# A change to a kernel

A Trainium2 kernel in raw Bass for eight cores. Each change is traced through the code before it is run; then its result is given, and at the end why.

## The inputs

From the reference program:

~~~python
D_MODEL = 1024
BATCH = 16
SEQ = 2048
DEPTH = 2
D_FF = ((8 * D_MODEL // 3 + 255) // 256) * 256
D_CONV = D_MODEL // 2
CONV_WIDTH = 31
D_SHORT = D_MODEL // 4
SHORT_WIDTH = 3
D_POOL = D_MODEL // 4
POOL_WINDOWS = (2, 4, 8, 16)
POOL_GROUPS = len(POOL_WINDOWS)
POOL_GROUP_DIM = D_POOL // POOL_GROUPS
N_BRANCH = 3
IN_COLS = 2 * D_CONV + 3 * D_SHORT + D_POOL + N_BRANCH * D_MODEL
EPS = 1e-6
_SPLITS = list(np.cumsum([D_CONV, D_CONV, D_SHORT, D_SHORT, D_SHORT, D_POOL]).tolist())
def setup_inputs(seed: int = 0) -> dict:
    key = jax.random.key(seed)
    ks = jax.random.split(key, 24)
    def dense(k, shape):
        return jax.random.normal(k, shape, jnp.float32) * (shape[-2] ** -0.5)
    def gain(k, shape, s=0.05):
        return 1.0 + s * jax.random.normal(k, shape, jnp.float32)
    def small(k, shape, s=0.02):
        return s * jax.random.normal(k, shape, jnp.float32)
    return {
        "x": jax.random.normal(ks[0], (BATCH, SEQ, D_MODEL), jnp.float32),
        "norm_ffn1_g": gain(ks[1], (DEPTH, D_MODEL)),
        "ffn1_w_gate": dense(ks[2], (DEPTH, D_MODEL, D_FF)),
        "ffn1_w_up": dense(ks[3], (DEPTH, D_MODEL, D_FF)),
        "ffn1_w_down": dense(ks[4], (DEPTH, D_FF, D_MODEL)),
        "norm_mix_g": gain(ks[5], (DEPTH, D_MODEL)),
        "w_in": dense(ks[6], (DEPTH, D_MODEL, IN_COLS)),
        "conv_dw": jax.random.normal(ks[7], (DEPTH, CONV_WIDTH, D_CONV), jnp.float32) * (CONV_WIDTH ** -0.5),
        "conv_b": small(ks[8], (DEPTH, D_CONV)),
        "conv_ln_g": gain(ks[9], (DEPTH, D_CONV)),
        "conv_ln_b": small(ks[10], (DEPTH, D_CONV)),
        "w_pa": dense(ks[11], (DEPTH, D_CONV, D_MODEL)),
        "short_dw": jax.random.normal(ks[12], (DEPTH, SHORT_WIDTH, D_SHORT), jnp.float32) * (SHORT_WIDTH ** -0.5),
        "w_pb": dense(ks[13], (DEPTH, D_SHORT, D_MODEL)),
        "pool_w": dense(ks[14], (DEPTH, POOL_GROUPS, POOL_GROUP_DIM, POOL_GROUP_DIM)),
        "pool_scale": gain(ks[15], (DEPTH, D_POOL), 0.1),
        "w_pc": dense(ks[16], (DEPTH, D_POOL, D_MODEL)),
        "w_o": dense(ks[17], (DEPTH, D_MODEL, D_MODEL)),
        "norm_ffn2_g": gain(ks[18], (DEPTH, D_MODEL)),
        "ffn2_w_gate": dense(ks[19], (DEPTH, D_MODEL, D_FF)),
        "ffn2_w_up": dense(ks[20], (DEPTH, D_MODEL, D_FF)),
        "ffn2_w_down": dense(ks[21], (DEPTH, D_FF, D_MODEL)),
        "final_norm_g": gain(ks[22], (D_MODEL,)),
    }
~~~

## The kernel

This version passes the check below. Parts that the changes do not touch are left out, as marked.

~~~python
import numpy as np
from contextlib import ExitStack
import concourse.bass as bass
import concourse.mybir as mybir
from concourse.bass_utils import run_bass_kernel_spmd
F32 = mybir.dt.float32
F32R = mybir.dt.float32r
BF16 = mybir.dt.bfloat16
ALU = mybir.AluOpType
AF = mybir.ActivationFunctionType
D_MODEL = 1024
BATCH = 16
SEQ = 2048
DEPTH = 2
D_FF = 2816
FC = D_FF // 128
KC = D_MODEL // 128
EPS = 1e-6
N_CORES = 8
TT = 512
NT = 2
T = TT * NT
HALVES = SEQ // T
FFN_GROUPS = [list(range(0, 11)), list(range(11, 22))]
NS = 8
UCOLS = 2048
CW = 31
HA = CW - 1
HU = 16
HB = 2
PL = 168
NP = DEPTH * PL + 8
P_N1, P_NM, P_N2, P_CW, P_CB, P_LG, P_LB, P_SW, P_PS = 0, 8, 16, 24, 148, 152, 156, 160, 166
NCONST = 32
W_IN_ORDER = [14, 15, 4, 0, 5, 1, 6, 2, 7, 3, 10, 12, 8, 11, 13, 9]
def _kxn_block(w, cidx):
    k = w.shape[0] // 128
    blk = w[:, cidx * 128:(cidx + 1) * 128].reshape(k, 128, 128)
    return np.ascontiguousarray(blk.transpose(1, 0, 2)).reshape(128, k * 128)
# ... lines 40 to 43 left out
        which = stage[4]
# ... lines 45 to 54 left out
def unit_rows(depth):
    rows = {}
    for l in range(depth):
        for stage in (("F", 0, 0, l, 1), ("M1", 0, 0, l), ("M2", 0, 0, l), ("F", 0, 0, l, 2)):
            for u in stage_units(stage):
                rows[u] = len(rows)
    return rows
def unit_cols(u):
    return len(u[3]) * 128 if u[0] == "wd" else UCOLS
# ... lines 64 to 97 left out
def build_poolw(inp, depth):
    pw = np.zeros((128, depth, 256), np.float32)
    for l in range(depth):
        for g in range(4):
            c, gg = g // 2, g % 2
            pw[gg * 64:(gg + 1) * 64, l, c * 128 + gg * 64:c * 128 + (gg + 1) * 64] = inp["pool_w"][l][g]
    return pw
def build_params(inp, depth):
    p = np.zeros((128, NP), np.float32)
    def pc(v):
        return np.ascontiguousarray(np.asarray(v, np.float32).reshape(-1, 128).T)
# ... lines 109 to 123 left out
def build_consts():
    c = np.zeros((128, NCONST), np.float32)
    wins = {(0, 0): 2, (0, 1): 4, (1, 0): 8, (1, 1): 16}
    for ch in range(2):
        for hf in range(2):
            w = wins[(ch, hf)]
            for t in range(16):
                c[hf * 64:(hf + 1) * 64, ch * 16 + t] = 1.0 / min(t + 1, w)
    return c
F, M1, M2 = "F", "M1", "M2"
STAGES = [
# ... lines 135 to 142 left out
]
N_ACT = 2 * len(FFN_GROUPS[0])
N_FIRST = 6
N_SLOT = 2 * (N_ACT + NT * KC)
CONV_OPS = 4 * CW
CONV_PRE = 8
def norm_after(stage):
    kind, s, hf, l = stage[:4]
    if kind == M2:
        return ("f2", s, hf, l)
    if stage[4] == 1:
        return ("mx", s, hf, l)
    return ("f1", s, hf, l + 1) if l + 1 < DEPTH else ("fin", s, hf, l)
def norm_of(stage):
    return ("f%d" % stage[4],) + stage[1:4]
def fresh(i):
    nxt = STAGES[i + 1] if i + 1 < len(STAGES) else None
    return norm_of(nxt) if nxt and nxt[0] == F and nxt[3:] == (0, 1) else None
def carried(i):
    if not i:
        return norm_of(STAGES[0])
    return fresh(i - 1) if STAGES[i - 1][0] == M1 else norm_after(STAGES[i - 1])
def carry_at(i):
    return 1 if i else 3
def gate_steps(i, g):
    n = len(FFN_GROUPS[g])
    nfb = N_FIRST if g == 0 and carried(i) == norm_of(STAGES[i]) else 0
    return ([(f, tt) for tt in range(NT) for f in range(nfb)]
            + [(f, tt) for f in range(nfb, n) for tt in range(NT)])
class Behind:
    def __init__(self, m):
        first, last = STAGES.index((M1,) + m), STAGES.index((M2,) + m)
        self.m = m
        self.stages = [i for i in range(first, last) if STAGES[i][0] == F]
        self.slots = N_SLOT * len(self.stages)
        end = self.slots - 1 if len(self.stages) == 1 else 116
        weight = []
        for i in self.stages:
            first = [2.7] * N_ACT
            if carried(i) is not None:
                first[2:4] = [0.0, 0.0]
            weight += first + [1.65] * (NT * KC) + [2.7] * N_ACT
            weight += [1.65] * (KC + 3) + [0.0] * 4 + [1.65]
        total = sum(weight[:end + 1])
        self.cum, t = [], 0.0
        for w in weight:
            t += w
            self.cum.append(min(CONV_OPS, CONV_PRE + round((CONV_OPS - CONV_PRE) * t / total)))
        self.done = [min(n for n in range(self.slots) if self.cum[n] >= (j + 1) * CW) for j in range(4)]
    def slot(self, i, n):
        return self.stages.index(i) * N_SLOT + n
    def conv(self, n):
        return range(self.cum[n - 1] if n else CONV_PRE, self.cum[n])
    def sums(self, n):
        return [j for j in range(1, 4) if self.done[j] + 1 == n]
    def step(self, n):
        return n - self.done[3] - 1
    def inside(self, step):
        return self.done[3] + 1 + step < self.slots
MIXERS = [st[1:4] for st in STAGES if st[0] == M1]
BEHIND = {m: Behind(m) for m in MIXERS}
def behind(i):
    for m in MIXERS:
        if i in BEHIND[m].stages:
            return BEHIND[m]
    return None
LN_SUM, LN_MM, LN_STAT, LN_RSTD, LN_A0, LN_S0, LN_A1, LN_S1 = 0, 3, 4, 5, 7, 8, 8, 9
class Count:
    def __init__(self, sem, known, step=1):
        self.sem, self.known, self.step = sem, known, step
        self.n, self.seen = 0, {}
    def mark(self, *key):
        self.n += self.step
        assert key not in self.seen, key
        self.seen[key] = self.n
        return self.step
    def at(self, *key):
        return self.known[key] if self.known else 1
class Ring:
    def __init__(self, size, known):
        self.size, self.known, self.turn, self.seen = size, known, [], {}
    def take(self, place, name, *key):
        n = len(self.turn)
        self.turn.append((name, key))
        self.seen[place] = n % self.size
        return n % self.size, (self.turn[n - self.size] if n >= self.size else None)
    def of(self, *place):
        return self.known[place] if self.known else 0
SEMS = ("gate up wd stat win lnmm poolmm tgmm ymm wo "
        "sq silu ln rs aga cg u lnsq lnl lnr aact pp tg "
        "const h act xup halo aa cb sbb u_halo s p r conv lnm lnq lnv lnsub lnap ysum tgs mg fin "
        "acc lns lnvs "
        "params consts poolw x0 x1 xs0 xs1").split()
DMA_SEMS = ("params", "consts", "poolw", "x0", "x1", "xs0", "xs1")
def build_program(depth, known=None):
    known = known or {}
    nc = bass.Bass("TRN2", target_bir_lowering=False)
    rows = unit_rows(depth)
    units = [(i, u) for i, st in enumerate(STAGES) for u in stage_units(st)]
    n_tiles = 2 * HALVES
    xT = nc.dram_tensor("xT", [n_tiles, 128, KC, T], F32, kind="ExternalInput").ap()
    wstream = nc.dram_tensor("wstream", [len(rows), 128, UCOLS], F32, kind="ExternalInput").ap()
    poolw_d = nc.dram_tensor("poolw", [128, depth, 256], F32, kind="ExternalInput").ap()
    params_d = nc.dram_tensor("params", [128, NP], F32, kind="ExternalInput").ap()
    consts_d = nc.dram_tensor("consts", [128, NCONST], F32, kind="ExternalInput").ap()
    yT = nc.dram_tensor("yT", [n_tiles, 128, KC, T], F32, kind="ExternalOutput").ap()
    xs_d = nc.dram_tensor("xs", [2, 128, KC, T], F32, kind="Internal").ap()
    es = ExitStack()
    with es:
        def sb(name, shape, dt):
            return es.enter_context(nc.sbuf_tensor(name, shape, dt))
        x = sb("x", [128, KC, T], F32)
        hs = [sb("h%d" % s, [128, KC, T], BF16) for s in range(2)]
        ring = sb("ring", [128, NS, UCOLS], BF16)
        sc = sb("sc", [128, 4, TT], F32)
        acc = sb("acc", [128, TT], F32)
# ... lines 259 to 261 left out
        lnv = sb("lnv", [128, NT, TT], F32)
        params = sb("params_sb", [128, NP], F32)
        consts = sb("consts_sb", [128, NCONST], F32)
        poolw = sb("poolw_sb", [128, depth, 256], BF16)
        cb2 = sb("cb2", [128, depth, 4], F32)
        ones = sb("ones", [128, 128], F32)
        epsc = sb("epsc", [128, 2], F32)
        a_flat = sb("a", [128, 4 * (T + HA)], F32)
        co_v = sb("co", [128, 4, T], F32)
        R3 = sb("R3", [128, 7168], F32)
        a_act = sb("a_act", [128, 4, T], BF16)
        sbb = sb("sbb", [128, 2, T], BF16)
        pp = sb("pp", [128, 2, T], BF16)
        halo_a = sb("halo_a", [128, 2, depth, 4, HA], F32)
        halo_cb = sb("halo_cb", [128, 2, depth, 2, HB], F32)
        halo_u = sb("halo_u", [128, 2, depth, 2, HU], F32)
        ps = es.enter_context(nc.psum_tensor("ps", [128, 8, TT], F32))
        act_v = R3[:, 0:5632].bitcast(BF16).rearrange("p (f t) -> p f t", f=11)
        a_v = a_flat[:, :].rearrange("p (c t) -> p c t", c=4)
        tgs = [v[:, 0:3 * 2 * TT].rearrange("p (i r t) -> p i r t", i=3, r=2) for v in (R3, a_flat)]
        mg_v = R3[:, 3072:7168].bitcast(BF16).rearrange("p (c t) -> p c t", c=KC)
        cb_v = R3[:, 0:2 * (T + HB)].rearrange("p (c t) -> p c t", c=2)
        s_v = R3[:, 2056:2056 + 2 * TT].rearrange("p (r t) -> p r t", r=2)
        r1_v = R3[:, 0:T + HU]
        r2_v = R3[:, 1040:1040 + T + HU]
        u_v = R3[:, 3080:3080 + 2 * (T + HU)].rearrange("p (c t) -> p c t", c=2)
        p_v = R3[:, 5160:5160 + T].bitcast(BF16).rearrange("p (c t) -> p c t", c=2)
        c16_v = R3[:, 6184:6200]
        corr_v = consts[:, 0:32].rearrange("p (c t) -> p c t", c=2)
        cnt = {nm: Count(es.enter_context(nc.semaphore("s_" + nm)), known.get(nm), 16 if nm in DMA_SEMS else 1)
               for nm in SEMS}
        slot_sem = [es.enter_context(nc.semaphore("s_ring%d" % i)) for i in range(NS)]
        banks = Ring(8, known.get("banks"))
        scr = Ring(4, known.get("scr"))
        accrs = Ring(3, known.get("accrs"))
        used = [None] * len(units)
        used_known = known.get("used")
        def tsl(tt):
            return slice(tt * TT, (tt + 1) * TT)
        def col(c):
            return params[:, c:c + 1]
        def tensor_program(e):
            unit = [0]
            seen_h = set()
            def next_unit(i, kind):
                n = unit[0]
                unit[0] = n + 1
                assert units[n][0] == i and units[n][1][0] == kind, (units[n], i, kind)
                return n
            def loaded(n):
                if used[n] is None:
                    e.wait_ge(slot_sem[n % NS], 16 * (n // NS + 1))
                    used[n] = ()
            def wslot(n, c0):
                return ring[:, n % NS, c0:c0 + 128]
            def take(name, *key):
                b, old = banks.take((name,) + key, name, *key)
                if old is not None:
                    e.wait_ge(cnt[old[0]].sem, cnt[old[0]].at(*old[1]))
                return b
            def stat(nk, tt):
                b = take("ln", nk, tt)
                e.wait_ge(cnt["acc"].sem, cnt["acc"].at(nk, tt, KC - 1))
                e.matmul(ps[:, b, :], ones[:, :].bitcast(F32R), accr[:, accrs.of("acc", nk, tt), :].bitcast(F32R),
                         start=True, stop=True).then_inc(cnt["stat"].sem, cnt["stat"].mark(nk, tt))
            def ln_mm(m, tt):
                for name, free in (("lns", "lnm"), ("lnvs", "lnv")):
                    b = take(free, m, tt)
                    e.wait_ge(cnt[name].sem, cnt[name].at(m, tt, 3))
                    e.matmul(ps[:, b, :], ones[:, :].bitcast(F32R),
                             accr[:, accrs.of(name, m, tt), :].bitcast(F32R), start=True,
                             stop=True).then_inc(cnt["lnmm"].sem, cnt["lnmm"].mark(name, m, tt))
            def with_h(s, nk, n, c0, tt, b):
                loaded(n)
                for kc in range(KC):
                    if (nk, tt, kc) not in seen_h:
                        seen_h.add((nk, tt, kc))
                        e.wait_ge(cnt["h"].sem, cnt["h"].at(nk, tt, kc))
                    mm = e.matmul(ps[:, b, :], wslot(n, c0 + kc * 128), hs[s][:, kc, tsl(tt)],
                                  start=(kc == 0), stop=(kc == KC - 1))
                return mm
            def ffn(i, st):
                s = st[1]
                nk, carry, bh = norm_of(st), carried(i), behind(i)
                slot = 0
                for g, grp in enumerate(FFN_GROUPS):
                    gu = [next_unit(i, "gu") for _ in grp]
                    for k, (f, tt) in enumerate(gate_steps(i, g)):
# ... lines 350 to 355 left out
                        used[gu[f]] = ("up", (i, g, f, NT - 1))
                        if g == 0 and k == carry_at(i) and carry is not None:
                            stat(carry, 1)
                        if bh is not None and bh.step(bh.slot(i, slot)) == LN_MM:
# ... lines 360 to 363 left out
                    for tt in range(NT):
                        for d in range(KC):
                            b = take("xup", i, g, tt, d)
                            loaded(wds[d])
                            for f in range(len(grp)):
                                if d == 0:
                                    e.wait_ge(cnt["act"].sem, cnt["act"].at(i, g, f, tt))
                                mm = e.matmul(ps[:, b, :], wslot(wds[d], f * 128),
                                              act_v[:, f, tsl(tt)], start=(f == 0), stop=(f == len(grp) - 1))
                            mm.then_inc(cnt["wd"].sem, cnt["wd"].mark(i, g, tt, d))
                            if g == 1 and tt == 1 and d == 1:
# ... lines 375 to 381 left out
            def mix_in(i, st):
                m, s = st[1:4], st[1]
                nk, carry, new = ("mx",) + st[1:4], carried(i), fresh(i)
                def chunk(n, o, tt, name, *key):
                    b = take(name, *key)
                    mm = with_h(s, nk, n, o * 1024, tt, b)
                    mm.then_inc(cnt["win"].sem, cnt["win"].mark(name, *key))
                    used[n] = ("win", (name,) + key)
# ... lines 390 to 415 left out
                if i == 1:
                    e.wait_ge(cnt["poolw"].sem, cnt["poolw"].at())
                for c in range(2):
                    for tt in range(NT):
                        b = take("pp", m, c, tt)
                        if tt == 0:
                            e.wait_ge(cnt["p"].sem, cnt["p"].at(m, c))
                        e.matmul(ps[:, b, :], poolw[:, st[3], c * 128:(c + 1) * 128], p_v[:, c, tsl(tt)],
                                 start=True, stop=True).then_inc(cnt["poolmm"].sem, cnt["poolmm"].mark(m, c, tt))
            def mix_out(i, st):
                m, s = st[1:4], st[1]
                nk, carry, bh = ("mx",) + st[1:4], carried(i), BEHIND[m]
                na, nb = [None] * KC, [None] * KC
                def gates(j):
# ... lines 430 to 444 left out
                def ys(j):
                    for tt in range(NT):
                        for k, (src, nk_, off) in enumerate(((a_act, 4, 1024), (sbb, 2, 1536), (pp, 2, 1792))):
# ... lines 448 to 452 left out
                            for kc in range(nk_):
                                if j == 0 and k == 0:
                                    e.wait_ge(cnt["aact"].sem, cnt["aact"].at(m, kc, tt))
                                mm = e.matmul(ps[:, b, :], wslot(nb[j], off + kc * 128), src[:, kc, tsl(tt)],
                                              start=(kc == 0), stop=(kc == nk_ - 1))
                            mm.then_inc(cnt["ymm"].sem, cnt["ymm"].mark(m, j, tt, k))
# ... lines 459 to 465 left out
                for tt in range(NT):
                    for d in range(KC):
                        b = take("xup", i, 0, tt, d)
                        loaded(wos[d // 2])
                        for kc in range(KC):
                            if d == 0:
                                e.wait_ge(cnt["mg"].sem, cnt["mg"].at(m, kc, tt))
                            mm = e.matmul(ps[:, b, :], wslot(wos[d // 2], (d % 2) * 1024 + kc * 128),
                                          mg_v[:, kc, tsl(tt)], start=(kc == 0), stop=(kc == KC - 1))
                        mm.then_inc(cnt["wo"].sem, cnt["wo"].mark(i, tt, d))
                        if tt == 1 and d == 1:
                            stat(norm_after(st), 0)
                for k, n in enumerate(wos):
                    used[n] = ("wo", (i, NT - 1, 2 * k + 1))
            e.wait_ge(cnt["const"].sem, cnt["const"].at("ones"))
            stat(norm_of(STAGES[0]), 0)
            for i, st in enumerate(STAGES):
                (ffn if st[0] == F else mix_in if st[0] == M1 else mix_out)(i, st)
            stat(norm_after(STAGES[-1]), 1)
            assert unit[0] == len(units)
        def scalar_program(e):
            def scratch(place, name, *key):
                k, old = scr.take(place, name, *key)
                if old is not None:
                    e.wait_ge(cnt[old[0]].sem, cnt[old[0]].at(*old[1]))
                return k
            def square(nk, tt, c):
                k = scratch(("sq", nk, tt, c), "acc", nk, tt, max(c, 1))
                e.activation(out=sc[:, k, :], in_=x[:, c, tsl(tt)], func=AF.Square).then_inc(
                    cnt["sq"].sem, cnt["sq"].mark(nk, tt, c))
            def squares_of_new(stage, tt):
                i = STAGES.index(stage)
                nm = "x%d" % tt
                for c in range(KC):
                    e.wait_ge(cnt[nm].sem, cnt[nm].at(i, c if i == 0 and tt == 0 else 0))
                    square(norm_of(stage), tt, c)
            def rstd(nk, tt):
                e.wait_ge(cnt["stat"].sem, cnt["stat"].at(nk, tt))
                e.activation(out=rs[:, tt, :], in_=ps[:, banks.of("ln", nk, tt), :], func=AF.Ln, bias=epsc[:, 0:1],
                             scale=1.0 / D_MODEL).then_inc(cnt["ln"].sem, cnt["ln"].mark(nk, tt))
                e.wait_ge(cnt["ln"].sem, cnt["ln"].at(nk, tt))
                e.activation(out=rs[:, tt, :], in_=rs[:, tt, :], func=AF.Exp, scale=-0.5).then_inc(
                    cnt["rs"].sem, cnt["rs"].mark(nk, tt))
            def ln_square(m, j):
                for tt in range(NT):
                    for jj in ((0, 1) if j == 1 else (j,)):
                        e.wait_ge(cnt["conv"].sem, cnt["conv"].at(m, jj, CW - 1))
                        k = scratch(("lnsq", m, tt, jj), "lnvs", m, tt, j)
                        e.activation(out=sc[:, k, :], in_=co_v[:, jj, tsl(tt)], func=AF.Square).then_inc(
                            cnt["lnsq"].sem, cnt["lnsq"].mark(m, tt, jj))
            def ln_rstd(m, tt):
                e.wait_ge(cnt["lnv"].sem, cnt["lnv"].at(m, tt))
                e.activation(out=lnv[:, tt, :], in_=lnv[:, tt, :], func=AF.Ln, bias=epsc[:, 1:2],
                             scale=1.0).then_inc(cnt["lnl"].sem, cnt["lnl"].mark(m, tt))
                e.wait_ge(cnt["lnl"].sem, cnt["lnl"].at(m, tt))
                e.activation(out=lnv[:, tt, :], in_=lnv[:, tt, :], func=AF.Exp, scale=-0.5).then_inc(
                    cnt["lnr"].sem, cnt["lnr"].mark(m, tt))
            def ln_silu(m, tt):
                pb = m[2] * PL
                for j in range(4):
                    e.wait_ge(cnt["lnap"].sem, cnt["lnap"].at(m, j, tt))
                    e.activation(out=a_act[:, j, tsl(tt)], in_=co_v[:, j, tsl(tt)], func=AF.Silu,
                                 bias=col(pb + P_LB + j), scale=col(pb + P_LG + j)).then_inc(
                        cnt["aact"].sem, cnt["aact"].mark(m, j, tt))
            def ln_behind(bh, n):
                for j in bh.sums(n):
                    ln_square(bh.m, j)
                if bh.step(n) == LN_RSTD:
                    ln_rstd(bh.m, 0)
                    ln_rstd(bh.m, 1)
                if bh.step(n) == LN_S0:
                    ln_silu(bh.m, 0)
                if bh.step(n) == LN_S1:
                    ln_silu(bh.m, 1)
            def ffn(i, st):
                nk, carry, bh, nxt = norm_of(st), carried(i), behind(i), norm_after(st)
                slot = 0
                for g, grp in enumerate(FFN_GROUPS):
                    for k, (f, tt) in enumerate(gate_steps(i, g)):
# ... lines 545 to 548 left out
                        if g == 0 and i == 0 and k == 0:
                            squares_of_new(st, 1)
                        if g == 0 and k == carry_at(i) and carry is not None:
                            rstd(carry, 1)
                        if bh is not None:
# ... lines 554 to 565 left out
            def mix_in(i, st):
                m, l = st[1:4], st[3]
                carry, new = carried(i), fresh(i)
                def evac(name, out, func, *key, **kw):
                    e.wait_ge(cnt["win"].sem, cnt["win"].at(name, *key))
                    e.activation(out=out, in_=ps[:, banks.of(name, *key), :], func=func, **kw).then_inc(
                        cnt[name].sem, cnt[name].mark(*key))
                def new_squares(tt, c0, c1):
                    nm = "x%d" % tt
                    e.wait_ge(cnt[nm].sem, cnt[nm].at(i + 1, 0))
                    for c in range(c0, c1):
                        square(new, tt, c)
# ... lines 578 to 599 left out
                for c in range(2):
                    for tt in range(NT):
                        e.wait_ge(cnt["poolmm"].sem, cnt["poolmm"].at(m, c, tt))
                        e.activation(out=pp[:, c, tsl(tt)], in_=ps[:, banks.of("pp", m, c, tt), :], func=AF.Copy,
                                     scale=col(l * PL + P_PS + c)).then_inc(cnt["pp"].sem, cnt["pp"].mark(m, c, tt))
            def mix_out(i, st):
                m = st[1:4]
                carry, bh, nxt = carried(i), BEHIND[m], norm_after(st)
                if not bh.inside(LN_SUM):
                    ln_square(m, 3)
# ... lines 610 to 613 left out
                                e.wait_ge(cnt["conv"].sem, cnt["conv"].at(m, 3, CW - 1))
                            if j > 1:
                                e.wait_ge(cnt["mg"].sem, cnt["mg"].at(m, j - 2, tt))
                            e.wait_ge(cnt["tgmm"].sem, cnt["tgmm"].at(m, j, tt, k))
                            e.activation(out=tgs[j % 2][:, k, tt, :], in_=ps[:, banks.of("tg", m, j, tt, k), :],
                                         func=AF.Tanh, scale=0.5).then_inc(
                                cnt["tg"].sem, cnt["tg"].mark(m, j, tt, k))
                        if j == 1 and tt == 0 and not bh.inside(LN_S0):
                            ln_silu(m, 0)
                        if j == 1 and tt == 1 and not bh.inside(LN_S1):
                            ln_silu(m, 1)
                    if j == 0:
                        if not bh.inside(LN_RSTD):
                            ln_rstd(m, 0)
                            ln_rstd(m, 1)
                        if carry is not None:
                            rstd(carry, 1)
                for tt in range(NT):
                    for d in range(KC):
                        e.wait_ge(cnt["xup"].sem, cnt["xup"].at(i, 0, tt, d))
                        square(nxt, tt, d)
                        if tt == 1 and d == 1:
                            rstd(nxt, 0)
            e.wait_ge(cnt["params"].sem, cnt["params"].at())
            e.wait_ge(cnt["const"].sem, cnt["const"].at("eps"))
            squares_of_new(STAGES[0], 0)
            rstd(norm_of(STAGES[0]), 0)
            for i, st in enumerate(STAGES):
                (ffn if st[0] == F else mix_in if st[0] == M1 else mix_out)(i, st)
            rstd(norm_after(STAGES[-1]), 1)
        def vector_program(e):
            def apply(nk, tt, c0=0, c1=KC):
                name, s, hf, l = nk
                gcol = {"f1": l * PL + P_N1, "mx": l * PL + P_NM, "f2": l * PL + P_N2, "fin": depth * PL}[name]
                e.wait_ge(cnt["rs"].sem, cnt["rs"].at(nk, tt))
                for c in range(c0, c1):
                    if name == "fin":
                        e.scalar_tensor_tensor(out=x[:, c, tsl(tt)], in0=x[:, c, tsl(tt)], scalar=col(gcol + c),
                                               in1=rs[:, tt, :], op0=ALU.mult, op1=ALU.mult).then_inc(
                            cnt["fin"].sem, cnt["fin"].mark(nk, tt, c))
                    else:
                        e.scalar_tensor_tensor(out=hs[s][:, c, tsl(tt)], in0=x[:, c, tsl(tt)], scalar=col(gcol + c),
                                               in1=rs[:, tt, :], op0=ALU.mult, op1=ALU.mult).then_inc(
                            cnt["h"].sem, cnt["h"].mark(nk, tt, c))
            def conv(m, n):
                j, k = n // CW, n % CW
                w = col(m[2] * PL + P_CW + n)
                if k == 0:
                    op = e.tensor_scalar(co_v[:, j, :], a_v[:, j, 0:T], w, cb2[:, m[2], j:j + 1], op0=ALU.mult,
                                         op1=ALU.add)
                else:
                    e.wait_ge(cnt["conv"].sem, cnt["conv"].at(m, j, k - 1))
                    op = e.scalar_tensor_tensor(out=co_v[:, j, :], in0=a_v[:, j, k:k + T], scalar=w,
                                                in1=co_v[:, j, :], op0=ALU.mult, op1=ALU.add)
                op.then_inc(cnt["conv"].sem, cnt["conv"].mark(m, j, k))
# ... lines 669 to 681 left out
            def ln_apply(m, tt):
                e.wait_ge(cnt["lnr"].sem, cnt["lnr"].at(m, tt))
                for j in range(4):
                    e.tensor_tensor(out=co_v[:, j, tsl(tt)], in0=co_v[:, j, tsl(tt)], in1=lnm[:, tt, :],
                                    op=ALU.subtract).then_inc(cnt["lnsub"].sem, cnt["lnsub"].mark(m, j, tt))
                for j in range(4):
                    e.wait_ge(cnt["lnsub"].sem, cnt["lnsub"].at(m, j, tt))
                    e.tensor_tensor(out=co_v[:, j, tsl(tt)], in0=co_v[:, j, tsl(tt)], in1=lnv[:, tt, :],
                                    op=ALU.mult).then_inc(cnt["lnap"].sem, cnt["lnap"].mark(m, j, tt))
            def run_behind(bh, n):
                for c in bh.conv(n):
                    conv(bh.m, c)
                if bh.step(n) == LN_STAT:
                    ln_stat(bh.m, 0)
                    ln_stat(bh.m, 1)
                if bh.step(n) == LN_A0:
                    ln_apply(bh.m, 0)
                if bh.step(n) == LN_A1:
                    ln_apply(bh.m, 1)
            def ffn(i, st):
                nk, carry, bh, nxt = norm_of(st), carried(i), behind(i), norm_after(st)
                slot = 0
                for g, grp in enumerate(FFN_GROUPS):
                    for k, (f, tt) in enumerate(gate_steps(i, g)):
                        e.wait_ge(cnt["silu"].sem, cnt["silu"].at(i, g, f, tt))
                        e.wait_ge(cnt["up"].sem, cnt["up"].at(i, g, f, tt))
                        e.tensor_tensor(out=act_v[:, f, tsl(tt)], in0=sc[:, scr.of("silu", i, g, f, tt), :],
                                        in1=ps[:, banks.of("act", i, g, f, tt), :], op=ALU.mult).then_inc(
                            cnt["act"].sem, cnt["act"].mark(i, g, f, tt))
                        if g == 0 and k == carry_at(i) + 1 and carry is not None:
                            apply(carry, 1, 0, 4)
                        if g == 0 and k == carry_at(i) + 2 and carry is not None:
                            apply(carry, 1, 4, 8)
                        if bh is not None:
                            run_behind(bh, bh.slot(i, slot))
                        slot += 1
                    for tt in range(NT):
                        for d in range(KC):
                            e.wait_ge(cnt["wd"].sem, cnt["wd"].at(i, g, tt, d))
                            e.scalar_tensor_tensor(out=x[:, d, tsl(tt)], in0=ps[:, banks.of("xup", i, g, tt, d), :],
                                                   scalar=0.5, in1=x[:, d, tsl(tt)], op0=ALU.mult,
                                                   op1=ALU.add).then_inc(cnt["xup"].sem, cnt["xup"].mark(i, g, tt, d))
                            if g == 1 and tt == 1 and 3 <= d < 7:
                                apply(nxt, 0, 2 * (d - 3), 2 * (d - 2))
                            if bh is not None:
                                run_behind(bh, bh.slot(i, slot))
                            slot += 1
            def mix_in(i, st):
                m, s, half, l = st[1:4], st[1], st[2], st[3]
                carry, new = carried(i), fresh(i)
                pb = l * PL
                before = [st_ for st_ in STAGES[:i] if st_[0] == M2]
                if before:
                    e.wait_ge(cnt["mg"].sem, cnt["mg"].at(before[-1][1:4], KC - 1, NT - 1))
                for j in range(4):
# ... lines 737 to 748 left out
                def tick(op):
                    op.then_inc(cnt["r"].sem, cnt["r"].mark(m, rn[0]))
                    rn[0] += 1
                def after_tick():
                    e.wait_ge(cnt["r"].sem, cnt["r"].at(m, rn[0] - 1))
                W = T + HU
# ... lines 755 to 796 left out
                def value(j, tt):
                    e.wait_ge(cnt["aga"].sem, cnt["aga"].at(m, j, tt))
                    e.wait_ge(cnt["win"].sem, cnt["win"].at("aa", m, j, tt))
                    e.scalar_tensor_tensor(out=a_v[:, j, HA + tt * TT:HA + (tt + 1) * TT],
                                           in0=sc[:, scr.of("aga", m, j, tt), :], scalar=1.0,
                                           in1=ps[:, banks.of("aa", m, j, tt), :], op0=ALU.add,
                                           op1=ALU.mult).then_inc(cnt["aa"].sem, cnt["aa"].mark(m, j, tt))
                    if tt == NT - 1 and half == 0:
                        e.wait_ge(cnt["aa"].sem, cnt["aa"].at(m, j, tt))
                        e.tensor_copy(halo_a[:, s, l, j, :], a_v[:, j, T:T + HA])
                value(0, 0)
                value(1, 0)
                if carry is not None:
                    apply(carry, 1, 0, 4)
                value(2, 0)
                if carry is not None:
                    apply(carry, 1, 4, 8)
                value(3, 0)
                pool_sums(0, False)
# ... lines 816 to 831 left out
                def product(c, tt):
                    e.wait_ge(cnt["cg"].sem, cnt["cg"].at(m, c, tt))
                    e.wait_ge(cnt["win"].sem, cnt["win"].at("cb", m, c, tt))
                    e.tensor_tensor(out=cb_v[:, c, HB + tt * TT:HB + (tt + 1) * TT], in0=sc[:, scr.of("cg", m, c, tt), :],
                                    in1=ps[:, banks.of("cb", m, c, tt), :], op=ALU.mult).then_inc(
                        cnt["cb"].sem, cnt["cb"].mark(m, c, tt))
                    if tt == NT - 1 and half == 0:
                        e.wait_ge(cnt["cb"].sem, cnt["cb"].at(m, c, tt))
                        e.tensor_copy(halo_cb[:, s, l, c, :], cb_v[:, c, T:T + HB])
# ... lines 841 to 854 left out
                def short_out(c, tt):
                    e.wait_ge(cnt["s"].sem, cnt["s"].at(m, c, tt, 2))
                    e.wait_ge(cnt["win"].sem, cnt["win"].at("sbb", m, c, tt))
                    e.tensor_tensor(out=sbb[:, c, tsl(tt)], in0=s_v[:, tt, :], in1=ps[:, banks.of("sbb", m, c, tt), :],
                                    op=ALU.mult).then_inc(cnt["sbb"].sem, cnt["sbb"].mark(m, c, tt))
                n = 0
                e.wait_ge(cnt["halo"].sem, cnt["halo"].at("a", m, 3))
                for c in range(2):
# ... lines 863 to 866 left out
                    if c == 0 and new is not None:
                        apply(new, 0)
                    for tt in range(NT):
                        short_conv(c, tt)
# ... lines 871 to 874 left out
            def mix_out(i, st):
                m = st[1:4]
                carry, bh, nxt = carried(i), BEHIND[m], norm_after(st)
                if not bh.inside(LN_STAT):
                    ln_stat(m, 0)
# ... lines 880 to 884 left out
                if carry is not None:
                    apply(carry, 1)
                for j in range(KC):
                    tgj = tgs[j % 2]
                    for tt in range(NT):
# ... lines 890 to 900 left out
                        e.wait_ge(cnt["tgs"].sem, cnt["tgs"].at(m, j, tt))
                        e.tensor_tensor(out=mg_v[:, j, tsl(tt)], in0=tgj[:, 0, tt, :], in1=tgj[:, 2, tt, :],
                                        op=ALU.add).then_inc(cnt["mg"].sem, cnt["mg"].mark(m, j, tt))
                for tt in range(NT):
                    nm = "x%d" % tt
                    if i in x_loads:
                        e.wait_ge(cnt[nm].sem, cnt[nm].at(i, 0))
                    for d in range(KC):
                        e.wait_ge(cnt["wo"].sem, cnt["wo"].at(i, tt, d))
                        e.scalar_tensor_tensor(out=x[:, d, tsl(tt)], in0=ps[:, banks.of("xup", i, 0, tt, d), :],
                                               scalar=0.5, in1=x[:, d, tsl(tt)], op0=ALU.mult, op1=ALU.add).then_inc(
                            cnt["xup"].sem, cnt["xup"].mark(i, 0, tt, d))
                        if tt == 1 and d >= 4:
                            apply(nxt, 0, 2 * (d - 4), 2 * (d - 3))
            e.memset(ones[:, :], 1.0).then_inc(cnt["const"].sem, cnt["const"].mark("ones"))
            e.memset(epsc[:, 0:1], EPS).then_inc(cnt["const"].sem, cnt["const"].mark("eps1"))
            e.memset(epsc[:, 1:2], 4.0 * EPS).then_inc(cnt["const"].sem, cnt["const"].mark("eps"))
            e.wait_ge(cnt["params"].sem, cnt["params"].at())
            e.wait_ge(cnt["consts"].sem, cnt["consts"].at())
            for l in range(depth):
                e.tensor_scalar(cb2[:, l, :], params[:, l * PL + P_CB:l * PL + P_CB + 4], 2.0, None,
                                op0=ALU.mult).then_inc(cnt["const"].sem, cnt["const"].mark("cb2", l))
            e.wait_ge(cnt["const"].sem, cnt["const"].at("cb2", depth - 1))
            apply(norm_of(STAGES[0]), 0)
            for i, st in enumerate(STAGES):
                (ffn if st[0] == F else mix_in if st[0] == M1 else mix_out)(i, st)
            apply(norm_after(STAGES[-1]), 1)
        def gpsimd_program(e):
            issued = [0]
            last_sum = [None]
            def issue():
                n = issued[0]
                if n >= len(units):
                    return
                issued[0] = n + 1
                if n >= NS:
                    name, key = used_known[n - NS] if used_known else ("up", (0, 0, 0, 0))
                    e.wait_ge(cnt[name].sem, cnt[name].at(*key))
                cols = unit_cols(units[n][1])
                e.dma_start(out=ring[:, n % NS, 0:cols], in_=wstream[rows[units[n][1]]][:, 0:cols]).then_inc(
                    slot_sem[n % NS], 16)
            def rounded(place, *key):
                k, old = accrs.take(place, *key)
                if old is not None:
                    e.wait_ge(cnt[old[0]].sem, cnt[old[0]].at(*old[1]))
                return accr[:, k, :].bitcast(F32R)
            def add_square(nk, tt, c):
                if c == 0:
                    return
                a = sc[:, scr.of("sq", nk, tt, 0), :] if c == 1 else acc[:, :]
                out = acc[:, :] if c < KC - 1 else rounded(("acc", nk, tt), "stat", nk, tt)
                e.wait_ge(cnt["sq"].sem, cnt["sq"].at(nk, tt, c))
                if last_sum[0] is not None:
                    e.wait_ge(cnt["acc"].sem, cnt["acc"].at(*last_sum[0]))
                e.tensor_tensor(out=out, in0=a, in1=sc[:, scr.of("sq", nk, tt, c), :], op=ALU.add).then_inc(
                    cnt["acc"].sem, cnt["acc"].mark(nk, tt, c))
                last_sum[0] = (nk, tt, c)
            def ln_sums(m, j):
                for tt in range(NT):
                    e.wait_ge(cnt["conv"].sem, cnt["conv"].at(m, j, CW - 1))
                    if j > 1:
                        e.wait_ge(cnt["lns"].sem, cnt["lns"].at(m, tt, j - 1))
                    a = co_v[:, 0, tsl(tt)] if j == 1 else lnm[:, tt, :]
                    out = lnm[:, tt, :] if j < 3 else rounded(("lns", m, tt), "lnmm", "lns", m, tt)
                    e.tensor_tensor(out=out, in0=a, in1=co_v[:, j, tsl(tt)], op=ALU.add).then_inc(
                        cnt["lns"].sem, cnt["lns"].mark(m, tt, j))
                    e.wait_ge(cnt["lnsq"].sem, cnt["lnsq"].at(m, tt, j))
                    if j > 1:
                        e.wait_ge(cnt["lnvs"].sem, cnt["lnvs"].at(m, tt, j - 1))
                    a = sc[:, scr.of("lnsq", m, tt, 0), :] if j == 1 else lnv[:, tt, :]
                    out = lnv[:, tt, :] if j < 3 else rounded(("lnvs", m, tt), "lnmm", "lnvs", m, tt)
                    e.tensor_tensor(out=out, in0=a, in1=sc[:, scr.of("lnsq", m, tt, j), :], op=ALU.add).then_inc(
                        cnt["lnvs"].sem, cnt["lnvs"].mark(m, tt, j))
            def ffn(i, st):
                bh, nxt = behind(i), norm_after(st)
                slot = 0
                for g, grp in enumerate(FFN_GROUPS):
                    for k, (f, tt) in enumerate(gate_steps(i, g)):
                        if tt == NT - 1:
                            issue()
                        if g == 0 and i == 0 and k == 0:
                            for c in range(KC):
                                add_square(norm_of(st), 1, c)
                        if bh is not None:
                            for j in bh.sums(bh.slot(i, slot)):
                                ln_sums(bh.m, j)
                        slot += 1
                    for tt in range(NT):
                        for d in range(KC):
                            if g == 1:
                                add_square(nxt, tt, d)
                            if bh is not None:
                                for j in bh.sums(bh.slot(i, slot)):
                                    ln_sums(bh.m, j)
                            if tt == NT - 1:
                                issue()
                            slot += 1
            def mix_in(i, st):
                new = fresh(i)
                for k in range(8):
                    issue()
                    if new is not None and k < 4:
                        add_square(new, 0, 2 * k)
                        add_square(new, 0, 2 * k + 1)
                    if new is not None and k == 6:
                        for c in range(KC):
                            add_square(new, 1, c)
            def mix_out(i, st):
                m = st[1:4]
                if not BEHIND[m].inside(LN_SUM):
                    ln_sums(m, 3)
                for j in range(KC):
                    issue()
                    issue()
                for tt in range(NT):
                    for d in range(KC):
                        add_square(norm_after(st), tt, d)
                        if tt == NT - 1 and d % 2:
                            issue()
            e.dma_start(out=poolw[:, :, :], in_=poolw_d).then_inc(cnt["poolw"].sem, cnt["poolw"].mark())
            for n in range(NS):
                issue()
            for c in range(KC):
                add_square(norm_of(STAGES[0]), 0, c)
            for i, st in enumerate(STAGES):
                (ffn if st[0] == F else mix_in if st[0] == M1 else mix_out)(i, st)
            assert issued[0] == len(units)
        x_users = [i for i, st in enumerate(STAGES) if st[0] != M1]
        x_moves = [(a, b) for a, b in zip(x_users, x_users[1:]) if STAGES[a][1:3] != STAGES[b][1:3]]
        x_loads = [b for a, b in x_moves]
        def sync_program(e):
            def store(i, tt):
                st = STAGES[i]
                nm = "xs%d" % tt
                nk = norm_after(st)
                if nk[0] == "fin":
                    e.wait_ge(cnt["fin"].sem, cnt["fin"].at(nk, tt, KC - 1))
                    to = yT[st[1] * HALVES + st[2], :, :, tsl(tt)]
                else:
                    e.wait_ge(cnt["xup"].sem, cnt["xup"].at(i, 1, tt, KC - 1))
                    to = xs_d[st[1], :, :, tsl(tt)]
                e.dma_start(out=to, in_=x[:, :, tsl(tt)]).then_inc(cnt[nm].sem, cnt[nm].mark(i))
            def load(i, tt):
                st = STAGES[i]
                nm = "x%d" % tt
                src = xT[st[1] * HALVES + st[2]] if st[0] == F else xs_d[st[1]]
                e.dma_start(out=x[:, :, tsl(tt)], in_=src[:, :, tsl(tt)]).then_inc(cnt[nm].sem, cnt[nm].mark(i, 0))
            for c in range(KC):
                e.dma_start(out=x[:, c, tsl(0)], in_=xT[0, :, c, tsl(0)]).then_inc(cnt["x0"].sem, cnt["x0"].mark(0, c))
            e.dma_start(out=params[:, :], in_=params_d).then_inc(cnt["params"].sem, cnt["params"].mark())
            e.dma_start(out=consts[:, :], in_=consts_d).then_inc(cnt["consts"].sem, cnt["consts"].mark())
            load(0, 1)
            for a, b in x_moves:
                for tt in range(NT):
                    store(a, tt)
                    nk = norm_after(STAGES[a])
                    if nk[0] != "fin":
                        e.wait_ge(cnt["h"].sem, cnt["h"].at(nk, tt, KC - 1))
                    e.wait_ge(cnt["xs%d" % tt].sem, cnt["xs%d" % tt].at(a))
                    load(b, tt)
            for tt in range(NT):
                store(len(STAGES) - 1, tt)
            for tt in range(NT):
                e.wait_ge(cnt["xs%d" % tt].sem, cnt["xs%d" % tt].at(len(STAGES) - 1))
        block = es.enter_context(nc.Block())
        block.tensor(tensor_program)
        block.scalar(scalar_program)
        block.vector(vector_program)
        block.gpsimd(gpsimd_program)
        block.sync(sync_program)
    counts = {nm: c.seen for nm, c in cnt.items()}
    counts["banks"], counts["scr"], counts["accrs"], counts["used"] = banks.seen, scr.seen, accrs.seen, used
    return nc, counts
def _to_tiles(xc):
    nseq = xc.shape[0]
    v = xc.reshape(nseq, HALVES, T, KC, 128)
    v = v.transpose(0, 1, 4, 3, 2)
    return np.ascontiguousarray(v).reshape(nseq * HALVES, 128, KC, T)
def _from_tiles(yt, nseq):
    v = yt.reshape(nseq, HALVES, 128, KC, T).transpose(0, 1, 4, 3, 2)
    return np.ascontiguousarray(v).reshape(nseq, SEQ, D_MODEL)
def kernel(**inputs):
# ... lines 1083 to 1086 left out
    pw = build_poolw(inp, DEPTH)
    params = build_params(inp, DEPTH)
    consts = build_consts()
    _, counts = build_program(DEPTH)
    nc, _ = build_program(DEPTH, counts)
    in_maps = []
    for i in range(N_CORES):
        xt = _to_tiles(x[i * seq_per_core:(i + 1) * seq_per_core])
        in_maps.append({"xT": xt, "wstream": ws, "poolw": pw, "params": params, "consts": consts})
    res = run_bass_kernel_spmd(nc, in_maps, core_ids=list(range(N_CORES)))
    outs = [_from_tiles(np.asarray(r["yT"]), seq_per_core) for r in res.results]
    return np.concatenate(outs, axis=0).astype(np.float32)
~~~

## The check

Each version is built for the chip and then run in the instruction-level simulator with its race detector on. The run must end, and the outputs must be finite and agree with the reference within bounds. A version can fail by a data race, a semaphore race, a deadlock, NaN or inf, wrong values, a read of memory that it has not written, or a refusal by the build. The simulator fills memory that was never written with NaN and refuses most reads of bytes that still belong to an earlier tile. The race detector takes semaphore waits and drains, with what follows from them, as order. Queue order serves between TensorE's matmuls and transposes, except in the row-tile case below; on another engine it does not order a compute instruction's write after an earlier compute instruction's read, whatever the distance. It also counts as data races, when nothing orders them, two engines on one PSUM bank and 32-partition quadrant, reads included; two matmuls from different row tiles of one tiling mode into one bank and quadrant; and two Pool instructions in which different Q7 cores both read or both write the same 16 partitions, the cores being counted from each operand's start partition. A wait on an engine's compute instruction covers its earlier compute instructions. Most reads of SBUF or PSUM bytes last written under another tensor's name are refused, padding included.

## Change 1, to the kernel above

~~~diff
--- before.py
+++ after.py
@@ -163,10 +163,12 @@
         return norm_of(STAGES[0])
     return fresh(i - 1) if STAGES[i - 1][0] == M1 else norm_after(STAGES[i - 1])
 def carry_at(i):
-    return 1 if i else 3
+    return 1 if i else 2
 def gate_steps(i, g):
     n = len(FFN_GROUPS[g])
-    nfb = N_FIRST if g == 0 and carried(i) == norm_of(STAGES[i]) else 0
+    nfb = 0
+    if g == 0 and carried(i) == norm_of(STAGES[i]):
+        nfb = N_FIRST if i else 4
     return ([(f, tt) for tt in range(NT) for f in range(nfb)]
             + [(f, tt) for f in range(nfb, n) for tt in range(NT)])
 class Behind:
@@ -290,6 +292,8 @@
         corr_v = consts[:, 0:32].rearrange("p (c t) -> p c t", c=2)
         cnt = {nm: Count(es.enter_context(nc.semaphore("s_" + nm)), known.get(nm), 16 if nm in DMA_SEMS else 1)
                for nm in SEMS}
+        first_sem = [[es.enter_context(nc.semaphore("s_first%d_%d" % (tt, c))) for c in range(KC // 2)]
+                     for tt in range(NT)]
         slot_sem = [es.enter_context(nc.semaphore("s_ring%d" % i)) for i in range(NS)]
         banks = Ring(8, known.get("banks"))
         scr = Ring(4, known.get("scr"))
@@ -495,9 +499,11 @@
                     cnt["sq"].sem, cnt["sq"].mark(nk, tt, c))
             def squares_of_new(stage, tt):
                 i = STAGES.index(stage)
-                nm = "x%d" % tt
                 for c in range(KC):
-                    e.wait_ge(cnt[nm].sem, cnt[nm].at(i, c if i == 0 and tt == 0 else 0))
+                    if i == 0 and c % 2 == 0:
+                        e.wait_ge(first_sem[tt][c // 2], 16)
+                    if i and c == 0:
+                        e.wait_ge(cnt["x%d" % tt].sem, cnt["x%d" % tt].at(i, 0))
                     square(norm_of(stage), tt, c)
             def rstd(nk, tt):
                 e.wait_ge(cnt["stat"].sem, cnt["stat"].at(nk, tt))
@@ -634,10 +640,10 @@
                         square(nxt, tt, d)
                         if tt == 1 and d == 1:
                             rstd(nxt, 0)
-            e.wait_ge(cnt["params"].sem, cnt["params"].at())
             e.wait_ge(cnt["const"].sem, cnt["const"].at("eps"))
             squares_of_new(STAGES[0], 0)
             rstd(norm_of(STAGES[0]), 0)
+            e.wait_ge(cnt["params"].sem, cnt["params"].at())
             for i, st in enumerate(STAGES):
                 (ffn if st[0] == F else mix_in if st[0] == M1 else mix_out)(i, st)
             rstd(norm_after(STAGES[-1]), 1)
@@ -709,8 +715,8 @@
                                         in1=ps[:, banks.of("act", i, g, f, tt), :], op=ALU.mult).then_inc(
                             cnt["act"].sem, cnt["act"].mark(i, g, f, tt))
                         if g == 0 and k == carry_at(i) + 1 and carry is not None:
-                            apply(carry, 1, 0, 4)
-                        if g == 0 and k == carry_at(i) + 2 and carry is not None:
+                            apply(carry, 1, 0, 4 if i else 8)
+                        if g == 0 and i and k == carry_at(i) + 2 and carry is not None:
                             apply(carry, 1, 4, 8)
                         if bh is not None:
                             run_behind(bh, bh.slot(i, slot))
@@ -978,9 +984,6 @@
                     for k, (f, tt) in enumerate(gate_steps(i, g)):
                         if tt == NT - 1:
                             issue()
-                        if g == 0 and i == 0 and k == 0:
-                            for c in range(KC):
-                                add_square(norm_of(st), 1, c)
                         if bh is not None:
                             for j in bh.sums(bh.slot(i, slot)):
                                 ln_sums(bh.m, j)
@@ -1017,11 +1020,16 @@
                         add_square(norm_after(st), tt, d)
                         if tt == NT - 1 and d % 2:
                             issue()
-            e.dma_start(out=poolw[:, :, :], in_=poolw_d).then_inc(cnt["poolw"].sem, cnt["poolw"].mark())
-            for n in range(NS):
-                issue()
+            issue()
             for c in range(KC):
                 add_square(norm_of(STAGES[0]), 0, c)
+            issue()
+            issue()
+            e.dma_start(out=poolw[:, :, :], in_=poolw_d).then_inc(cnt["poolw"].sem, cnt["poolw"].mark())
+            for c in range(KC):
+                add_square(norm_of(STAGES[0]), 1, c)
+            for n in range(3, NS):
+                issue()
             for i, st in enumerate(STAGES):
                 (ffn if st[0] == F else mix_in if st[0] == M1 else mix_out)(i, st)
             assert issued[0] == len(units)
@@ -1045,11 +1053,15 @@
                 nm = "x%d" % tt
                 src = xT[st[1] * HALVES + st[2]] if st[0] == F else xs_d[st[1]]
                 e.dma_start(out=x[:, :, tsl(tt)], in_=src[:, :, tsl(tt)]).then_inc(cnt[nm].sem, cnt[nm].mark(i, 0))
-            for c in range(KC):
-                e.dma_start(out=x[:, c, tsl(0)], in_=xT[0, :, c, tsl(0)]).then_inc(cnt["x0"].sem, cnt["x0"].mark(0, c))
+            def first_load(tt):
+                for c in range(0, KC, 2):
+                    e.dma_start(out=x[:, c:c + 2, tsl(tt)], in_=xT[0, :, c:c + 2, tsl(tt)]).then_inc(
+                        first_sem[tt][c // 2], 16)
+            first_load(0)
             e.dma_start(out=params[:, :], in_=params_d).then_inc(cnt["params"].sem, cnt["params"].mark())
             e.dma_start(out=consts[:, :], in_=consts_d).then_inc(cnt["consts"].sem, cnt["consts"].mark())
-            load(0, 1)
+            e.wait_ge(slot_sem[1], 16)
+            first_load(1)
             for a, b in x_moves:
                 for tt in range(NT):
                     store(a, tt)
~~~

### Trace

1. The diff, hunk by hunk.
- `carry_at(0)` goes from 3 to 2. Stages with `i > 0` keep 1.
- `gate_steps`: for `i = 0`, `nfb` goes from 6 to 4. Other stages keep 6 or 0.
- `first_sem[tt][c]`: 2 x 4 new semaphores.
- `squares_of_new`: for stage 0 the waits go to `first_sem`, one per pair of chunks.
- Scalar: the `params` wait moves behind the first `squares_of_new` and `rstd`.
- Vector: for `i = 0` one `apply(carry, 1, 0, 8)` at `k = 3` replaces two halves.
- GpSimd: the `tt = 1` sums leave `ffn`. The prologue becomes issue 0, sums of tt 0, issues 1 and 2, `poolw`, sums of tt 1, issues 3..7.
- Sync: `first_load` replaces the eight `x0` loads and `load(0, 1)`. A wait on `slot_sem[1]` comes before `first_load(1)`.

2. Semaphore budget. `SEMS` holds 10 + 13 + 22 + 3 + 7 = 55 names. With 8 ring and 8 new semaphores that is 71, under the 256 on the core, of which some are reserved. The names `s_first0_0`… clash with none of the others. No tile is added.

3. Gate order for stage 0. `carried(0)` equals `norm_of(STAGES[0])`, so `nfb = 4`: k = 0..3 are (0..3, tt 0), k = 4..7 are (0..3, tt 1), k = 8, 9 are (4, 0), (4, 1), and the last is k = 21, (10, 1). The count is still 8 + 14 = 22, equal to `N_ACT`. There are still 11 steps with `tt == NT - 1`, so GpSimd makes 11 issues here as before. `Behind` gets its stages from between an M1 and its M2, so its weights do not involve stage 0.

4. Does h of tt 1 arrive before it is needed? Tensor runs `stat(carry, 1)` at k = 2, Scalar `rstd(carry, 1)` at k = 2, and Vector `apply(carry, 1, 0, 8)` at k = 3. Tensor first reads h of tt 1 at k = 4 and waits on `h` for each kc. Vector's k = 3 product needs only gate and up of k = 3, which precede that wait on Tensor. The second Vector condition has `and i`, so `h` is marked exactly once per (tt, c). For `i > 0` the two conditions evaluate as before.

5. Could the moved GpSimd sums deadlock? Scalar's order is squares tt 0, `rstd` tt 0, then ffn k = 0, where `squares_of_new(st, 1)` follows. Lines 545 to 548 are not shown; a silu write ahead of the squares is taken as the harder case.
- The tt 0 squares need `first_load(0)`, issued with no wait. GpSimd adds them after issue 0.
- Tensor's k = 0 needs unit 0 and h of tt 0, both available without unit 1.
- The scratch ring has 4 slots. Squares tt 0 are turns 0..7, silu k = 0 is turn 8, squares tt 1 are turns 9..16. Turn 9 waits for turn 5's `acc(tt 0, 5)`. Turn 12 (c = 3) reuses turn 8 and needs the k = 0 product on Vector, which needs only unit 0. Turn 13 needs `acc(tt 1, 1)`, which GpSimd makes from squares 0 and 1.
- GpSimd therefore finishes the tt 1 sums without units 3..7 and then issues those. Tensor needs unit 2 at k = 2 and unit 3 at k = 3, after `stat` tt 1. That `stat` waits for `acc(tt 1, 7)`, which does not need unit 3.
No cycle appears.

6. Is there a cycle through Sync? `e.wait_ge(slot_sem[1], 16)` needs unit 1's DMA, issued after the tt 0 sums. These need only `first_load(0)`, already issued on the same queue. `params` and `consts` are issued before the wait too, so Vector's first `apply` can run. The chain is linear.

7. Can that new wait be met by another increment? Unit 9 also raises `slot_sem[1]`, to 32. Its issue waits for the use of unit 1, `("up", (0, 0, 1, 1))`, which is k = 5. That step needs h of tt 1, hence `rs`, `stat`, `acc`, `sq` and `first_sem[1]`, whose DMAs Sync issues after the wait. Unit 9's increments thus follow Sync's wait as well as Tensor's `loaded(1)`. Only unit 1 can meet it. The Trainium skill's DMA page warns about two in-flight DMAs on one semaphore; here the second starts after the first has landed.

8. The new loads. `x[:, c:c + 2, tsl(tt)]` is [128, 2, 512] on both sides, fp32 with no cast, legal on Sync. Each of the eight DMAs owns one semaphore, and 16 is its full count. Scalar waits at c = 0, 2, 4, 6, and pair c/2 covers chunks c and c + 1. Thus all of x is landed before its square. Vector's `apply` reads x behind `rs`, which follows `stat`, `acc(…, 7)` and the last square. Later in-place `xup` writes also descend from this.

9. The removed `x0`/`x1` marks. Do any printed waits still ask for key `(0, …)`? `squares_of_new` uses `cnt["x%d"]` only under `if i`. `new_squares` asks for `(i + 1, 0)`, and `mix_out` for `(i, 0)` when `i in x_loads`. All those come from `load(b, tt)`, whose marks now start at 16. The counts follow from the first build, so the lookups agree.

10. The moved `params` wait. The squares take no parameter, and `rstd` uses `epsc`, guarded by the kept `const` wait at `eps`. The first Scalar reader of `params` is inside the stage loop, after the wait. Vector has its own.

11. Accumulator hazards. The `tt 1, c = 1` add writes `acc` after the tt 0, c = 7 add read it. `last_sum` makes it wait on `acc(tt 0, 7)`. `accrs` turns 0 and 1 are taken in the former order, with no old owner, and the next takes wait on `stat`. The issue count is 1 + 2 + 5 = 8, so the final assert over `units` is unaffected.

12. PSUM. With gate and up taking a bank each (lines 350 to 355 are not shown), `stat` tt 0 is turn 0, k = 0..2 are turns 1..6, `stat` tt 1 is turn 7 in bank 7, and k = 3 starts at bank 0. That bank waits for `ln` of tt 0. Bank 7 returns at turn 15, waiting for `ln` of tt 1, which Scalar issues at k = 2. Every reuse still goes through `take`'s wait on the recorded reader.

13. Poolw. Its DMA is issued later, but stage 1 still waits on `poolw` before the first pool matmul.

14. Weighing. No fault was found. The riskiest new access is Sync's wait on the shared `slot_sem[1]`; the wait in `issue` on `("up", (0, 0, 1, 1))` closes it, since that step depends on `first_load(1)`. The hidden ffn lines leave a small uncertainty. The forecast is a pass.

Verdict before the run: it passes the check (chance of passing: 90 in 100).

### Result

The version passed the check. It also gave the right result on a Trainium2 chip.

## Why change 1 passed

A near version failed with a semaphore race:

~~~text
SemaphoreRace: Activation (I-29667) waits for semaphore $151 s_x0 >= 16, which can be met by SP (I-47444) (incremented it to 16) and also by SP (I-47450) (incremented it to 112): on hardware the wait may pass after either.
~~~

From that version to this one (the hunks that bear on the fault; one other is left out):

~~~diff
--- before.py
+++ after.py
@@ -293,4 +293,6 @@
         cnt = {nm: Count(es.enter_context(nc.semaphore("s_" + nm)), known.get(nm), 16 if nm in DMA_SEMS else 1)
                for nm in SEMS}
+        first_sem = [[es.enter_context(nc.semaphore("s_first%d_%d" % (tt, c))) for c in range(KC // 2)]
+                     for tt in range(NT)]
         slot_sem = [es.enter_context(nc.semaphore("s_ring%d" % i)) for i in range(NS)]
         banks = Ring(8, known.get("banks"))
@@ -498,7 +500,9 @@
             def squares_of_new(stage, tt):
                 i = STAGES.index(stage)
-                nm = "x%d" % tt
                 for c in range(KC):
-                    e.wait_ge(cnt[nm].sem, cnt[nm].at(i, c if i == 0 else 0))
+                    if i == 0 and c % 2 == 0:
+                        e.wait_ge(first_sem[tt][c // 2], 16)
+                    if i and c == 0:
+                        e.wait_ge(cnt["x%d" % tt].sem, cnt["x%d" % tt].at(i, 0))
                     square(norm_of(stage), tt, c)
             def rstd(nk, tt):
@@ -1050,11 +1054,13 @@
                 src = xT[st[1] * HALVES + st[2]] if st[0] == F else xs_d[st[1]]
                 e.dma_start(out=x[:, :, tsl(tt)], in_=src[:, :, tsl(tt)]).then_inc(cnt[nm].sem, cnt[nm].mark(i, 0))
-            for c in range(KC):
-                e.dma_start(out=x[:, c, tsl(0)], in_=xT[0, :, c, tsl(0)]).then_inc(cnt["x0"].sem, cnt["x0"].mark(0, c))
+            def first_load(tt):
+                for c in range(0, KC, 2):
+                    e.dma_start(out=x[:, c:c + 2, tsl(tt)], in_=xT[0, :, c:c + 2, tsl(tt)]).then_inc(
+                        first_sem[tt][c // 2], 16)
+            first_load(0)
             e.dma_start(out=params[:, :], in_=params_d).then_inc(cnt["params"].sem, cnt["params"].mark())
             e.dma_start(out=consts[:, :], in_=consts_d).then_inc(cnt["consts"].sem, cnt["consts"].mark())
             e.wait_ge(slot_sem[1], 16)
-            for c in range(KC):
-                e.dma_start(out=x[:, c, tsl(1)], in_=xT[0, :, c, tsl(1)]).then_inc(cnt["x1"].sem, cnt["x1"].mark(0, c))
+            first_load(1)
             for a, b in x_moves:
                 for tt in range(NT):
~~~

The riskiest place is the opening load of `x`. The change moves Scalar's `e.wait_ge(cnt["params"].sem, ...)` behind the first squares, so those squares run while the loads are still in flight.

The near version kept eight chunk DMAs raising one `s_x0`, with Scalar waiting for each multiple of 16. Its message says `s_x0 >= 16` can be met by I-47444 (to 16) and also by I-47450 (to 112): I-47444 is likely the first chunk's DMA and I-47450 the seventh's, as 112 = 7 x 16. Increments from DMAs in flight together are unordered, so the count does not name chunk 0. The rule is the message's; the Trainium skill's DMA page agrees, asking for one semaphore per in-flight slot.

The passing version gives each two-chunk DMA its own `first_sem[tt][c // 2]`, raised once by 16, and Scalar waits on it at even `c`; only that DMA can meet the wait.

The shared `x0` loads also stood in the passing kernel. There Scalar first waited on `params`, whose DMA Sync issues after all eight. Why that kernel passed was not run separately.

The trace in hindsight. The forecast was right. Step 8 decided it: each of the eight DMAs owns one semaphore, and 16 is its full count. Step 10 treats the moved `params` wait only as a guard on parameters and does not see that it stood ahead of every `x0` wait in the earlier kernel; step 14 ranks `slot_sem[1]` as riskiest, while the near version, which has that wait too, was stopped on `s_x0`.

Step 11 is false at "the next takes wait on `stat`": `accrs` is `Ring(3, ...)`, so turn 2 also has no old owner, and turn 3 is the first to wait.

Steps 5 and 12 rested partly on left-out ffn lines. The pass settles their doubt about a deadlock or bank conflict in the simulator.

To carry over. When a wait is moved later on an engine, check which shared-semaphore DMA waits behind it relied on it; if several DMAs in flight raise one semaphore, intermediate counts identify none of them, so give each its own.
